# A change to a kernel

A Trainium2 kernel in Tile for eight cores. Each change is traced through the code before it is run; then its result is given, and at the end why.

## The inputs

From the reference program:

~~~python
D_MODEL = 1024
BATCH = 1
SEQ = 2048
DEPTH = 1
CHUNK = 64
EPS = 1e-6
HG_WIDTH = D_MODEL // 2
HG_DK = 128
HG_DV = 128
HG_HEADS = HG_WIDTH // HG_DK
RW_WIDTH = D_MODEL - HG_WIDTH
RW_HEAD = 64
RW_HEADS = RW_WIDTH // RW_HEAD
RW_DECAY_LORA = 64
RW_A_LORA = 64
RW_GATE_LORA = 128
RW_GN_EPS = 64e-5
HG_COLS = 4 * HG_WIDTH
RW_COLS = 3 * RW_WIDTH + RW_DECAY_LORA + RW_A_LORA + RW_GATE_LORA
IN_COLS = HG_COLS + RW_COLS
D_FF = ((8 * D_MODEL // 3 + 255) // 256) * 256
kernel_name = 'hymba_hgrn2_rwkv7_hybrid_block'
_drawn_inputs = setup_float32
def setup_float32(seed: int = 0) -> dict:
    key = jax.random.key(0)
    ks = jax.random.split(key, 24)
    f32 = jnp.float32
    nrm = lambda k, shape, s: jax.random.normal(k, shape, f32) * s
    return {
        'x': jax.random.normal(ks[0], (BATCH, SEQ, D_MODEL), f32),
        'norm1_w': 1.0 + nrm(ks[1], (DEPTH, D_MODEL), 0.05),
        'w_in': nrm(ks[2], (DEPTH, D_MODEL, IN_COLS), D_MODEL ** -0.5),
        'hg_lower_bounds': nrm(ks[3], (DEPTH + 1, HG_WIDTH), 0.1),
        'hg_norm_w': 1.0 + nrm(ks[4], (DEPTH, HG_WIDTH), 0.05),
        'rw_mix': jax.random.uniform(ks[5], (DEPTH, RW_COLS), f32),
        'rw_w0': jax.random.uniform(ks[6], (DEPTH, RW_WIDTH), f32, -5.0, -0.5),
        'rw_w2': nrm(ks[7], (DEPTH, RW_DECAY_LORA, RW_WIDTH), 0.1 * RW_DECAY_LORA ** -0.5),
        'rw_a0': nrm(ks[8], (DEPTH, RW_WIDTH), 0.5),
        'rw_a2': nrm(ks[9], (DEPTH, RW_A_LORA, RW_WIDTH), 0.5 * RW_A_LORA ** -0.5),
        'rw_g2': nrm(ks[10], (DEPTH, RW_GATE_LORA, RW_WIDTH), RW_GATE_LORA ** -0.5),
        'rw_k_k': 0.85 + nrm(ks[11], (DEPTH, RW_WIDTH), 0.05),
        'rw_k_a': 1.0 + nrm(ks[12], (DEPTH, RW_WIDTH), 0.05),
        'rw_r_k': nrm(ks[13], (DEPTH, RW_HEADS, RW_HEAD), 0.1),
        'rw_ln_w': 1.0 + nrm(ks[14], (DEPTH, RW_WIDTH), 0.05),
        'rw_ln_b': nrm(ks[15], (DEPTH, RW_WIDTH), 0.02),
        'w_out': nrm(ks[16], (DEPTH, D_MODEL, D_MODEL), D_MODEL ** -0.5),
        'norm2_w': 1.0 + nrm(ks[17], (DEPTH, D_MODEL), 0.05),
        'ffn_w1': nrm(ks[18], (DEPTH, D_MODEL, D_FF), D_MODEL ** -0.5),
        'ffn_w3': nrm(ks[19], (DEPTH, D_MODEL, D_FF), D_MODEL ** -0.5),
        'ffn_w2': nrm(ks[20], (DEPTH, D_FF, D_MODEL), D_FF ** -0.5),
        'final_norm_w': 1.0 + nrm(ks[21], (D_MODEL,), 0.05),
    }
def setup_float32(seed=0):
    import zlib
    import numpy as np
    out = dict(_drawn_inputs(seed))
    spreads = {}
    factors = {'hg_lower_bounds': 8.0,
     'hg_norm_w': 2.844,
     'rw_w2': 8.0,
     'rw_k_k': 3.921,
     'rw_k_a': 2.761,
     'rw_ln_w': 3.086,
     'rw_ln_b': 7.759,
     'norm2_w': 2.686}
    for name, (base, spread) in spreads.items():
        noise = np.random.default_rng([zlib.crc32(name.encode()), seed]).standard_normal(out[name].shape)
        drawn = base * np.exp(spread * noise) if base else spread * noise
        out[name] = __import__('jax').numpy.asarray(drawn.astype(out[name].dtype))
    for name, factor in factors.items():
        out[name] = (out[name] * factor).astype(out[name].dtype)
    return out
def setup_inputs():
    return {k: jnp.asarray(v).astype(jnp.bfloat16) for k, v in setup_float32(0).items()}
~~~

## The kernel

This version passes the check below.

~~~python
import itertools
import math
import ml_dtypes
import numpy as np
import concourse.bass as bass
from concourse import mybir
from concourse.libnrt import PhysicalAddress, get_dma_mask_from_physical, logical_to_physical_core_id
AF = mybir.ActivationFunctionType
OP = mybir.AluOpType
BF = mybir.dt.bfloat16
F32 = mybir.dt.float32
P = 128
GROUPS = [list(range(8))]
C0 = math.exp(-0.5)
EPS = 1e-6
GN_EPS = 64e-5
def input_shard_spec():
    return {}
def _consts():
    i = np.arange(P)
    eye = np.eye(P)
    blk = (i[:, None] // 64 == i[None, :] // 64).astype(np.float64)
    cols = [eye, blk, eye - blk / 64, blk / 64, np.full((P, P), 1 / 128.0)]
    s, t = (i % 64)[:, None], np.arange(64)[None, :]
    cols += [-(t > s).astype(np.float64), (t >= s).astype(np.float64)]
    cols.append((s == t).astype(np.float64))
    for b in (1, 2, 4, 8, 16, 32):
        cols.append((((t // b) % 2 == 1) & (s // b == t // b - 1)).astype(np.float64))
    return np.concatenate(cols, axis=1).astype(ml_dtypes.bfloat16)
def _select():
    sel = np.zeros((8, 16, 2))
    for c in range(8):
        if c > 0:
            sel[c, c - 1, 0] = 1
        sel[c, 7 + c, 1] = 1
    return sel.astype(ml_dtypes.bfloat16)
def kernel(tc, ins, outs):
    nc = tc.nc
    V, A, G, T = nc.vector, nc.scalar, nc.gpsimd, nc.tensor
    out = outs[0]
    pid = nc.partition_id()
    cdram = nc.inline_tensor(_consts(), name="consts_tab")
    sdram = nc.inline_tensor(_select(), name="select_tab")
    NCON = _consts().shape[1]
    const = tc.alloc_tile_pool(name="const", bufs=1)
    wst = tc.alloc_tile_pool(name="wst", bufs=4)
    main = tc.alloc_tile_pool(name="main", bufs=1)
    segp = tc.alloc_tile_pool(name="segp", bufs=2)
    tmp = tc.alloc_tile_pool(name="tmp", bufs=2)
    psa = tc.alloc_tile_pool(name="psa", bufs=3, space=bass.MemoryType.PSUM)
    psb = tc.alloc_tile_pool(name="psb", bufs=2, space=bass.MemoryType.PSUM)
    def behind(a, b):
        tc.add_manual_dep(a.ins, b.ins.name, mybir.DependencyInfo(mybir.DependencyClass.NoSync, mybir.DependencyReason.DATA), reason="order")
    phase = dict(pre=None, insts=[], ln=False, hg=True)
    def act(out_, in_, func, **kw):
        i = A.activation(out_, in_, func, **kw)
        if func not in (AF.Square, AF.Identity):
            if phase["pre"] is not None:
                behind(i, phase["pre"])
            phase["insts"].append(i)
        return i
    def table(name):
        p = A.preload_act_table_set(name)
        if phase["pre"] is not None:
            behind(p, phase["pre"])
        for i in phase["insts"]:
            behind(p, i)
        phase.update(pre=p, insts=[], ln="log" in name)
    def pa(s, shape, dt=F32, name="pa"):
        return psa.tile(shape, dt, tag=f"a{s}", name=name)
    def pb(shape, dt=F32, name="pb"):
        return psb.tile(shape, dt, tag="b", name=name)
    x = ins["x"][0]
    xs = [main.tile([P, 1024], BF, name=f"x{s}") for s in range(2)]
    xh = tmp.tile([16, 1024], BF, tag="k2", bufs=3, name="xh")
    con = const.tile([P, NCON], BF, name="con")
    sel = const.tile([16, 2], BF, name="sel")
    table("exp_and_others")
    nc.sync.dma_start(out=xs[0][:], in_=x[bass.ds(pid * 128, 128), :])
    nc.scalar.dma_start(out=xs[1][:], in_=x[bass.ds(pid * 128 + 1024, 128), :])
    nc.scalar.dma_start(out=con[:, 0:P], in_=cdram[:, 0:P])
    nc.sync.dma_start(out=xh[:], in_=x.rearrange("(c r) d -> c r d", r=128)[:, 127, :])
    nc.scalar.dma_start(out=sel[:], in_=sdram[bass.ds(pid, 1), :, :].rearrange("o r c -> (o r) c"))
    c_ = lambda k, n=1: con[:, k * P:(k + n) * P]
    ident, jones, cent, j64, hones = (c_(k) for k in range(5))
    h_ = lambda k, n=1: con[:, 5 * P + 64 * k:5 * P + 64 * (k + n)]
    mask_ar = h_(0, 2).rearrange("p (a t) -> p a t", a=2)
    hgm, id64 = h_(1), h_(2)
    levs = {b: h_(3 + k) for k, b in enumerate((1, 2, 4, 8, 16, 32))}
    def param_rows(tile, names, eng, off=0):
        for nm, r in names:
            ap = ins[nm]
            if nm == "rw_r_k":
                src = ap[0].rearrange("(j q) k -> j (q k)", q=2)
            elif nm == "hg_lower_bounds":
                src = ap.rearrange("l (r p) -> (l r) p", p=P)
            else:
                src = ap[0].rearrange("(r p) -> r p", p=P)
            eng.dma_start(out=tile[off:off + r, :], in_=src)
            off += r
    prow1 = const.tile([30, P], BF, name="prow1")
    prow2 = const.tile([40, P], BF, name="prow2")
    param_rows(prow1, [("norm1_w", 8), ("rw_mix", 14), ("rw_w0", 4), ("rw_a0", 4)], G)
    param_rows(prow2, [("norm2_w", 8), ("rw_k_k", 4), ("rw_k_a", 4), ("rw_r_k", 4)], G)
    w_in = ins["w_in"][0].rearrange("(k p) n -> p k n", p=P)
    def load_win(c0, n, parts=1):
        t = wst.tile([P, 8, 512], BF, tag="w", name="wchunk")
        m = n // parts
        for i in range(parts):
            nc.sync.dma_start(out=t[:, :, i * m:(i + 1) * m], in_=w_in[:, :, c0 + i * m:c0 + (i + 1) * m])
        return t
    HGC = 2048
    w_lin = load_win(HGC + 1536, 256)
    nc.scalar.dma_start(out=con[:, P:NCON], in_=cdram[:, P:NCON])
    w_k = load_win(HGC + 512, 512, 2)
    param_rows(prow2, [("rw_ln_w", 4), ("rw_ln_b", 4), ("hg_norm_w", 4), ("hg_lower_bounds", 8)], nc.sync, 20)
    w2p = const.tile([P, 512], BF, name="w2p")
    a2p = const.tile([P, 512], BF, name="a2p")
    g2s = const.tile([P, 512], BF, name="g2s")
    nc.scalar.dma_start(out=w2p[0:64, :], in_=ins["rw_w2"][0])
    nc.scalar.dma_start(out=a2p[64:128, :], in_=ins["rw_a2"][0])
    nc.scalar.dma_start(out=g2s[:], in_=ins["rw_g2"][0])
    nhalf = const.tile([P, 1], F32, name="nhalf")
    G.memset(nhalf[:], -0.5)
    c_eps = const.tile([P, 1], F32, name="c_eps")
    G.memset(c_eps[:], EPS)
    c_gn = const.tile([P, 1], F32, name="c_gn")
    G.memset(c_gn[:], GN_EPS)
    c_ln = const.tile([P, 1], F32, name="c_ln")
    G.memset(c_ln[:], 10.0 * math.log(2.0))
    c_lh = const.tile([P, 1], F32, name="c_lh")
    G.memset(c_lh[:], math.log(0.5))
    c_one = const.tile([P, 1], F32, name="c_one")
    G.memset(c_one[:], 1.0)
    prm = const.tile([P, 70], F32, name="prm")
    pp = pa(0, [P, 30], BF)
    T.transpose(pp[:], prow1[:], ident[0:30, 0:30])
    V.tensor_copy(prm[:, 0:30], pp[:])
    nw1, mix, a0h, w0h = prm[:, 0:8], prm[:, 8:22], prm[:, 26:30], prm[:, 22:26]
    nw2, kkw, kaw, rkw = prm[:, 30:38], prm[:, 38:42], prm[:, 42:46], prm[:, 46:50]
    lnw, lnb, hgn = prm[:, 50:54], prm[:, 54:58], prm[:, 58:62]
    omix = const.tile([P, 14], F32, name="omix")
    V.tensor_scalar(omix[:], mix, -1.0, 1.0, OP.mult, OP.add)
    V.tensor_scalar(prm[:, 22:30], prm[:, 22:30], 0.5, None, OP.mult)
    def rstd_of(src, n, name, pool=None):
        junk = (pool or tmp).tile([P, 1024], BF, tag="k2", bufs=1 if pool else 3, name="junk")
        ss = (pool or tmp).tile([P, 1], F32, tag="ss", bufs=2, name="ss")
        act(junk[0:n, :], src, AF.Square, accum_out=ss[0:n, :])
        ms = (pool or tmp).tile([P, 1], F32, tag="ms", bufs=2, name="ms")
        V.tensor_scalar(ms[0:n, :], ss[0:n, :], 1.0 / 1024, EPS, OP.mult, OP.add)
        rs = (pool or tmp).tile([P, 1], F32, tag="rs", bufs=2, name=name)
        if phase["ln"]:
            act(rs[0:n, :], ms[0:n, :], AF.Ln)
            act(rs[0:n, :], rs[0:n, :], AF.Exp, scale=-0.5)
        else:
            G.tensor_tensor(rs[0:n, :], ms[0:n, :], nhalf[0:n, :], OP.pow)
        return rs
    bc3 = lambda ap, n: ap.unsqueeze(2).to_broadcast([P, ap.shape[1], n])
    hT = main.tile([P, 8, 258], BF, name="hT")
    for s in range(2):
        rs = rstd_of(xs[s][:], P, "rs")
        xn = tmp.tile([P, 1024], BF, tag="k2", bufs=3, name="xn")
        V.tensor_scalar(xn[:], xs[s][:], rs[:], None, OP.mult)
        pt = pb([P, 8, 128], BF)
        for k in range(8):
            T.transpose(pt[:, k, :], xn[:, k * P:(k + 1) * P], ident)
        V.tensor_tensor(hT[:, :, 129 * s + 1:129 * s + 129], pt[:], bc3(nw1, 128), OP.mult)
    rs = rstd_of(xh[:], 16, "rsh")
    xhn = tmp.tile([16, 1024], BF, tag="k2", bufs=3, name="xhn")
    V.tensor_scalar(xhn[:], xh[:], rs[0:16, :], None, OP.mult)
    ph = pb([P, 8, 2])
    for k in range(8):
        T.matmul(ph[:, k, :], lhsT=xhn[:, k * P:(k + 1) * P], rhs=sel[:], start=True, stop=True)
    V.tensor_tensor(hT[:, :, 0:258:129], ph[:], bc3(nw1, 2), OP.mult)
    G.memset(w2p[64:128, :], 0.0)
    G.memset(a2p[0:64, :], 0.0)
    rs64 = const.tile([P, 1024], BF, name="rs64")
    G.memset(rs64[:], 1.0)
    G.memset(rs64[:].rearrange("p (a t) -> p a t", t=64)[:, :, 0:1], 0.0)
    last_mm, turn = [None], [0]
    def proj(w, c0, one_tag=False):
        turn[0] += 1
        ps = pa(0, [P, 258]) if one_tag and phase["hg"] else pb([P, 258]) if one_tag or turn[0] % 2 else pa(1, [P, 258])
        for k in range(8):
            last_mm[0] = T.matmul(ps[:], lhsT=w[:, k, c0:c0 + P], rhs=hT[:, k, :], start=k == 0, stop=k == 7)
        v = ps[:].rearrange("p (s t) -> p s t", s=2)
        return v[:, :, 1:129], v[:, :, 0:128]
    def shifted(w, c0, ct, dst, one_tag=False):
        cur, prev = proj(w, c0, one_tag)
        t1 = tmp.tile([P, 2, 128], F32, tag="f1", bufs=3, name="t1")
        act(t1[:], cur, AF.Identity, scale=omix[:, ct:ct + 1])
        V.scalar_tensor_tensor(dst, prev, mix[:, ct:ct + 1], t1[:], OP.mult, OP.add)
    big = lambda name, dt=BF: main.tile([P, 2, 4, 128], dt, name=name)
    b1 = lambda name, shape=(P, 2, 512), dt=BF: tmp.tile(list(shape), dt, tag="b2" if dt == BF else "f2", bufs=5 if dt == BF else 3, name=name)
    flat = lambda t: t.rearrange("p s j t -> p (s j t)")
    cn = lambda t: t.rearrange("p s j (n t) -> p (s j n) t", n=2)
    sgf, kf, qf, gn = big("sgf", F32), big("kf"), big("qf"), big("gn")
    vhg = main.tile([P, 2, 512], BF, name="vhg")
    sgm, aT, gT = big("sgm", F32), big("aT"), big("gT")
    kT, rT, vT = big("kT"), big("rT"), big("vT")
    lin = main.tile([P, 2, 128], BF, name="lin")
    l12 = tmp.tile([P, 2, 128], F32, tag="f1", bufs=3, name="l12")
    shifted(w_lin, 0, 12, l12[:])
    act(lin[0:64], l12[0:64], AF.Tanh)
    V.tensor_copy(lin[64:128], l12[64:128])
    dg = main.tile([P, 2, 128], BF, name="dg")
    l13 = tmp.tile([P, 2, 128], F32, tag="f1", bufs=3, name="l13")
    shifted(w_lin, 128, 13, l13[:])
    td = tmp.tile([P, 2, 128], F32, tag="f1", bufs=3, name="td")
    act(td[:], l13[:], AF.Tanh, scale=0.5)
    G.tensor_scalar(dg[:], td[:], 0.5, 0.5, OP.mult, OP.add)
    for j in range(4):
        ps = pb([P, 2, 2, 128])
        T.matmul(ps[:, 0], lhsT=w2p[:, j * P:(j + 1) * P], rhs=lin[:], start=True, stop=True)
        T.matmul(ps[:, 1], lhsT=a2p[:, j * P:(j + 1) * P], rhs=lin[:], start=True, stop=True)
        for k, (dst, b) in enumerate(((sgm, w0h), (aT, a0h))):
            ts = tmp.tile([P, 2, 128], F32, tag="f1", bufs=3, name="ts")
            act(ts[:], ps[:, k], AF.Tanh, scale=0.5, bias=b[:, j:j + 1])
            G.tensor_scalar(dst[:, :, j, :], ts[:], 0.5, 0.5, OP.mult, OP.add)
    def late_params():
        pp = pa(0, [P, 40], BF)
        with tc.issue_after(last_mm[0].ins):
            T.transpose(pp[:], prow2[:], ident[0:40, 0:40])
        V.tensor_copy(prm[:, 30:70], pp[:])
        V.tensor_scalar(oka[:], kaw, -1.0, 1.0, OP.mult, OP.add)
        V.tensor_sub(lb[:], prm[:, 62:66], prm[:, 66:70])
        act(lb[:], lb[:], AF.Tanh, scale=0.5)
        V.tensor_scalar(holb[:], lb[:], -0.25, 0.25, OP.mult, OP.add)
        V.tensor_scalar(hlb[:], lb[:], 0.25, 0.75, OP.mult, OP.add)
        V.tensor_scalar(hgnh[:], hgn, 0.5, None, OP.mult)
    oka, lb, holb, hlb, hgnh = (const.tile([P, 4], F32, name=n) for n in ("oka", "lb", "holb", "hlb", "hgnh"))
    def hg_proj():
        w = load_win(512, 512)
        yield
        for h in range(4):
            cur, _ = proj(w, h * P, True)
            t = tmp.tile([P, 2, 128], F32, tag="f1", bufs=3, name="sg")
            act(t[:], cur, AF.Tanh, scale=0.5)
            V.tensor_scalar(sgf[:, :, h, :], t[:], holb[:, h:h + 1], hlb[:, h:h + 1], OP.mult, OP.add)
            G.tensor_scalar(kf[:, :, h, :], sgf[:, :, h, :], -1.0, 1.0, OP.mult, OP.add)
            yield
        w = load_win(0, 512)
        for h in range(4):
            cur, _ = proj(w, h * P, True)
            t = tmp.tile([P, 2, 128], BF, tag="s1", bufs=8, name="sil")
            act(t[:], cur, AF.Tanh, scale=0.5)
            V.scalar_tensor_tensor(qf[:, :, h, :], t[:], 1.0, cur, OP.add, OP.mult)
            yield
        w = load_win(1024, 512)
        for s in range(2):
            ps = pb([P, 512])
            for k in range(8):
                T.matmul(ps[:], lhsT=hT[:, k, 129 * s + 1:129 * s + 129], rhs=w[:, k, :], start=k == 0, stop=k == 7)
            A.copy(vhg[:, s, :], ps[:])
            yield
    def gate_proj(w):
        gTw = late["gTw"] = main.tile([P, 2, 4, 128], BF, name="gTw", tag="rT")
        for j in range(4):
            ps = pa(1, [P, 2, 128])
            T.matmul(ps[:], lhsT=g2s[:, j * P:(j + 1) * P], rhs=dg[:], start=True, stop=True)
            A.copy(gT[:, :, j, :], ps[:])
            A.mul(gTw[:, :, j, :], ps[:], lnw[:, j:j + 1])
            yield
        pend = []
        for h in range(4):
            ps = pa(1, [P, 258])
            for k in range(8):
                T.matmul(ps[:], lhsT=w[:, k, h * P:(h + 1) * P], rhs=hT[:, k, :], start=k == 0, stop=k == 7)
                if k == 6 and pend:
                    V.scalar_tensor_tensor(*pend.pop(), OP.mult, OP.mult)
                if k < 7:
                    yield
            cur = ps[:].rearrange("p (s t) -> p s t", s=2)[:, :, 1:129]
            t = tmp.tile([P, 2, 128], F32, tag="f1", bufs=3, name="sil")
            V.tensor_scalar(t[:], cur, -80.0, None, OP.max)
            act(t[:], t[:], AF.Exp, scale=-1.0)
            act(t[:], t[:], AF.Ln, bias=c_one[:])
            act(t[:], t[:], AF.Exp, scale=-1.0)
            pend.append((gn[:, :, h, :], t[:], hgn[:, h:h + 1], cur))
            yield
        yield
        V.scalar_tensor_tensor(*pend.pop(), OP.mult, OP.mult)
    st = lambda name, shape, dt=BF, n=1: segp.tile(list(shape), dt, tag=name, name=name, bufs=n)
    bdsc = main.tile([P, 2, 4, 128], BF, name="bdsc")
    G.memset(bdsc[:], 0.0)
    hsnd = main.tile([P, 8, 2, 66], BF, name="hsnd")
    G.memset(hsnd[:, :, :, 65:66], 0.0)
    late = {}
    rs64f = rs64[:]
    heads = [(j, q) for j in range(4) for q in range(2)]
    H = lambda n: slice(64 * n, 64 * n + 64)
    hg = {}
    rw = [dict(), dict()]
    def hg_local():
        table("natural_log_exp_and_others")
        lf = b1("lf", (P, 2, 4, 128), F32)
        act(flat(lf[:]), flat(sgf[:]), AF.Ln)
        hb = b1("hb", (P, 2, 4, 128), F32)
        V.tensor_tensor_scan(flat(hb[:]), rs64f, flat(lf[:]), 0.0, OP.mult, OP.add)
        yield
        hbc = cn(hb[:])
        hc = b1("hc", (P, 2, 4, 128), F32)
        G.tensor_tensor(cn(hc[:]), hbc, hbc[:, :, 32:33].to_broadcast([P, 16, 64]), OP.subtract)
        ex, ex2 = b1("ex"), b1("ex2")
        fl3 = lambda t: t[:].rearrange("p s t -> p (s t)")
        act(fl3(ex), flat(hc[:]), AF.Exp, bias=c_lh[:])
        act(fl3(ex2), flat(hc[:]), AF.Exp, scale=-1.0)
        eref, elr, dec = (main.tile([P, 16], F32, name=n) for n in ("eref", "elr", "dec"))
        act(eref[:], hbc[:, :, 32], AF.Exp)
        act(elr[:], cn(hc[:])[:, :, 63], AF.Exp)
        act(dec[:], hbc[:, :, 63], AF.Exp)
        yield
        qe = main.tile([P, 2, 4, 128], BF, name="qe", tag="kT")
        ke = b1("ke", (P, 2, 4, 128))
        V.tensor_tensor(flat(ke[:]), fl3(ex2), flat(kf[:]), OP.mult)
        V.tensor_tensor(flat(qe[:]), fl3(ex), flat(qf[:]), OP.mult)
        keu = b1("keu", (P, 2, 4, 128))
        G.tensor_tensor(cn(keu[:]), cn(ke[:]), elr[:].unsqueeze(2).to_broadcast([P, 16, 64]), OP.mult)
        d4 = dec[:].rearrange("p (s h n) -> p s h n", s=2, h=4)
        for s in range(2):
            V.tensor_tensor(hsnd[:, :, s, 64:65].rearrange("p (h v) o -> p h v o", h=4), d4[:, s, :, 0:1].unsqueeze(2).to_broadcast([P, 4, 2, 1]),
                            d4[:, s, :, 1:2].unsqueeze(2).to_broadcast([P, 4, 2, 1]), OP.mult)
        yield
        u0s = []
        for s in range(2):
            ps = pb([P, 4, 64])
            for n in range(2):
                for h in range(4):
                    T.matmul(ps[H(n), h, :], lhsT=ke[:, s, h, H(n)], rhs=qe[:, s, h, H(n)], start=True, stop=True)
            for n in range(2):
                V.tensor_tensor(bdsc[H(n), s, :, H(n)], ps[H(n)], hgm[H(n)].unsqueeze(1).to_broadcast([64, 4, 64]), OP.mult)
            pst = pb([P, 4, 128], BF)
            for h in range(4):
                T.transpose(pst[:, h, :], keu[:, s, h, :], ident)
            ket = tmp.tile([P, 4, 128], BF, tag="s1", bufs=8, name="ket")
            A.copy(ket[:], pst[:])
            yield
            u0 = main.tile([P, 4, 128], BF, name=f"u0_{s}")
            for n in range(2):
                ps = pb([P, 4, 128])
                for h in range(4):
                    T.matmul(ps[:, h], lhsT=ket[H(n), h, :], rhs=vhg[H(n), s, h * P:(h + 1) * P], start=True, stop=True)
                if n == 0:
                    A.copy(u0[:], ps[:])
                else:
                    for h in range(4):
                        V.scalar_tensor_tensor(hsnd[:, 2 * h:2 * h + 2, s, 0:64], u0[:, h, :].rearrange("p (v c) -> p v c", v=2),
                                               dec[:, s * 8 + h * 2 + 1:s * 8 + h * 2 + 2], ps[:, h].rearrange("p (v c) -> p v c", v=2), OP.mult, OP.add)
                yield
            u0s.append(u0)
        eh = main.tile([P, 16], BF, name="eh")
        e2v = lambda t: t[:].rearrange("p (m n) -> p m n", n=2)
        V.tensor_copy(e2v(eh)[:, :, 0], e2v(eref)[:, :, 0])
        V.tensor_tensor(e2v(eh)[:, :, 1], e2v(dec)[:, :, 0], e2v(eref)[:, :, 1], OP.mult)
        for s in range(2):
            G.tensor_tensor(u0s[s][:], u0s[s][:], eref[:].rearrange("p (s h n) -> p s h n", s=2, h=4)[:, s, :, 1:2].to_broadcast([P, 4, 128]), OP.mult)
        yield
        hg.update(eh=eh, qe=qe, u0=u0s)
    def a2a(dst, src):
        with tc.collective(replica_groups=GROUPS, shared_outs=[dst], sems=1) as cc:
            (sem,) = cc.sems
            inc = cc.remote_dma_broadcast_einops(dst, src, remote_sem=sem, rearrange="R P S F -> S P R F")
            cc.wait_inc(sem, inc, acquire=[dst])
    def hg_exchange():
        hrcv = late["hrcv"] = main.tile([P, 8, 2, 66], BF, name="hrcv", tag="aT")
        a2a(hrcv[:].rearrange("p c s f -> p c (s f)"), hsnd[:].rearrange("p c s f -> p c (s f)"))
    def hg_chain():
        HST = late["HST"] = main.tile([P, 8, 2, 64], BF, name="HST", tag="kf")
        hrcv = late["hrcv"]
        V.memset(HST[:, 0, 0, :], 0.0)
        for k in range(15):
            c, s, c1, s1 = k % 8, k // 8, (k + 1) % 8, (k + 1) // 8
            V.scalar_tensor_tensor(HST[:, c1, s1, :], HST[:, c, s, :], hrcv[:, c, s, 64:65], hrcv[:, c, s, 0:64], OP.mult, OP.add)
            yield
    def hg_return():
        HST, hin = late["HST"], main.tile([P, 8, 2, 64], BF, name="hin", tag="qf")
        late["hin"] = hin
        a2a(hin[:].rearrange("p c s f -> p c (s f)"), HST[:].rearrange("p c s f -> p c (s f)"))
    kraw, kp = big("kraw"), big("kp")
    ew = {}
    def rw_decay():
        cw = b1("cw", (P, 2, 4, 128), F32)
        V.tensor_tensor_scan(flat(cw[:]), rs64f, flat(sgm[:]), 0.0, OP.mult, OP.add)
        cwc = b1("cwc", (P, 2, 4, 128), F32)
        cwv = cn(cw[:])
        V.tensor_tensor(cn(cwc[:]), cwv, cwv[:, :, 31:32].to_broadcast([P, 16, 64]), OP.subtract)
        cwx = b1("cwx", (P, 2, 4, 128), F32)
        G.tensor_tensor(flat(cwx[:]), flat(cwc[:]), flat(sgm[:]), OP.subtract)
        yield
        e1, e2, e3 = (main.tile([P, 2, 4, 128], BF, name=n) for n in ("e1", "e2", "e3"))
        emid, wc = (main.tile([P, 16], BF, name=n) for n in ("emid", "wc"))
        act(flat(e1[:]), flat(cwc[:]), AF.Exp, scale=-C0)
        act(flat(e3[:]), flat(cwc[:]), AF.Exp, scale=C0)
        act(flat(e2[:]), flat(cwx[:]), AF.Exp, scale=-C0)
        act(emid[:], cwv[:, :, 31], AF.Exp, scale=-C0)
        act(wc[:], cwv[:, :, 63], AF.Exp, scale=-C0)
        dgw = main.tile([P, 2, 4, 128], BF, name="dgw")
        G.tensor_tensor(cn(dgw[:]), id64.unsqueeze(1).to_broadcast([P, 16, 64]), wc[:].unsqueeze(2).to_broadcast([P, 16, 64]), OP.mult)
        ew.update(e1=e1, e2=e2, e3=e3, emid=emid, dgw=dgw)
        yield
    def rw_keys():
        for j in range(4):
            V.tensor_scalar(kraw[:, :, j, :], kT[:, :, j, :], kkw[:, j:j + 1], None, OP.mult)
        sq = b1("sq", (P, 2, 4, 128))
        sqi = act(flat(sq[:]), flat(kraw[:]), AF.Square)
        nrm, inv, kkn, bb = b1("nrm", (P, 2, 512), F32), b1("inv"), b1("kkn"), b1("bb")
        for s in range(2):
            ps = pa(s, [P, 512])
            T.matmul(ps[:], lhsT=jones, rhs=sq[:, s].rearrange("p j t -> p (j t)"), start=True, stop=True)
            V.tensor_scalar(nrm[:, s, :], ps[:], 1e-24, None, OP.max)
        yield
        table("natural_log_exp_and_others")
        behind(phase["pre"], sqi)
        for s in range(2):
            act(nrm[:, s, :], nrm[:, s, :], AF.Ln, scale=float(2 ** 20))
            act(inv[:, s, :], nrm[:, s, :], AF.Exp, scale=-0.5, bias=c_ln[:])
        table("exp_and_others")
        b16 = main.tile([P, 4, 2, 2, 512], BF, name="b16", tag="rcv")
        arr, btk, btu, aru = (b16[:, k] for k in range(4))
        sj = lambda t, s: t[:, s].rearrange("p j t -> p (j t)")
        e1l = cn(ew["e1"][:])[:, :, 63]
        for j in range(4):
            V.tensor_scalar(kp[:, :, j, :], aT[:, :, j, :], kaw[:, j:j + 1], oka[:, j:j + 1], OP.mult, OP.add)
        V.tensor_tensor(flat(kp[:]), flat(kp[:]), flat(kT[:]), OP.mult)
        yield
        for s in range(2):
            V.tensor_tensor(kkn[:, s, :], sj(kraw, s), inv[:, s, :], OP.mult)
            V.tensor_tensor(bb[:, s, :], kkn[:, s, :], sj(aT, s), OP.mult)
            V.tensor_tensor(arr[:, s, 0, :], kkn[:, s, :], sj(ew["e2"], s), OP.mult)
            V.tensor_tensor(btk[:, s, 0, :], bb[:, s, :], sj(ew["e3"], s), OP.mult)
            V.tensor_tensor(btk[:, s, 1, :], sj(kp, s), sj(ew["e3"], s), OP.mult)
            G.tensor_tensor(btu[:, s].rearrange("p a (m t) -> p a m t", t=64), btk[:, s].rearrange("p a (m t) -> p a m t", t=64),
                            e1l[:, 8 * s:8 * s + 8].unsqueeze(1).unsqueeze(3).to_broadcast([P, 2, 8, 64]), OP.mult)
            yield
        ew.update(arr=arr, btk=btk, aru=aru, btu=btu)
    def rw_recep():
        arr, aru = ew["arr"], ew["aru"]
        for s in range(2):
            V.tensor_tensor(arr[:, s, 1, :], rT[:, s].rearrange("p j t -> p (j t)"), ew["e1"][:, s].rearrange("p j t -> p (j t)"), OP.mult)
            G.tensor_tensor(aru[:, s].rearrange("p a (m t) -> p a m t", t=64), arr[:, s].rearrange("p a (m t) -> p a m t", t=64),
                            ew["emid"][:, 8 * s:8 * s + 8].unsqueeze(1).unsqueeze(3).to_broadcast([P, 2, 8, 64]), OP.mult)
            yield
        brk = ew["brk"] = main.tile([P, 2, 4, 128], BF, name="brk", tag="kraw")
        V.tensor_tensor(flat(brk[:]), flat(rT[:]), flat(kp[:]), OP.mult)
        for j in range(4):
            V.tensor_scalar(brk[:, :, j, :], brk[:, :, j, :], rkw[:, j:j + 1], None, OP.mult)
        yield
    def tokmajor(s, src, dst, scale=None):
        ps = pa(s, [P, 4, 128], BF)
        for j in range(4):
            T.transpose(ps[:, j, :], src[:, j * P:(j + 1) * P], ident)
        pv = ps[:].rearrange("p j (q k) -> p (j q) k", q=2)
        if scale is None:
            A.copy(dst, pv)
        else:
            A.mul(dst, pv, scale)
    def rw_local(s):
        d = rw[s]
        arr, btk = ew["arr"][:, s], ew["btk"][:, s]
        AB, AK = st(f"AB{s}", (P, 8, 2, 64)), st(f"AK{s}", (P, 8, 2, 64))
        mbc = mask_ar.unsqueeze(1).to_broadcast([P, 4, 2, 64])
        def score(k, dst):
            for q in range(2):
                ps = pa(s, [P, 4, 2, 64])
                for j in range(4):
                    for n in range(2):
                        c = slice(j * P + 64 * n, j * P + 64 * n + 64)
                        T.matmul(ps[H(n), j], lhsT=btk[H(q), k, c], rhs=arr[H(q), :, c], start=True, stop=True)
                V.tensor_tensor(dst[:, q::2], ps[:], mbc, OP.mult)
        score(0, AB)
        yield
        mt = AB[:, :, 0, :]
        bcl = lambda m: m.unsqueeze(1).to_broadcast([P, 8, 64])
        mb = {}
        for b in (1, 2, 4, 8, 16, 32):
            mb[b] = tmp.tile([P, 8, 64], BF, tag=f"mb{s}" if b > 1 else f"Y{s}", bufs=5 if b > 1 else 2, name="mb")
        V.tensor_tensor(mb[1][:], mt, bcl(levs[1]), OP.mult)
        Tt = tmp.tile([P, 8, 64], BF, tag=f"Tt{s}", bufs=2, name="Tt")
        V.tensor_tensor(Tt[:], mb[1][:], bcl(id64), OP.add)
        V.tensor_tensor(mb[2][:], mt, bcl(levs[2]), OP.mult)
        V.tensor_tensor(mb[4][:], mt, bcl(levs[4]), OP.mult)
        for b in (8, 16, 32):
            G.tensor_tensor(mb[b][:], mt, bcl(levs[b]), OP.mult)
        ps = pa(s, [P, 8, 64])
        for h in range(8):
            for n in range(2):
                T.matmul(ps[H(n), h], lhsT=Tt[H(n), h, :], rhs=ident[H(n), H(n)], start=True, stop=True)
        Tm = tmp.tile([P, 8, 64], BF, tag=f"Tm{s}", bufs=2, name="Tm")
        A.copy(Tm[:], ps[:])
        yield
        fl = lambda t: t[:].rearrange("p h t -> p (h t)")
        for b in (2, 4, 8, 16, 32):
            ps = pa(s, [P, 8, 64])
            for h in range(8):
                for n in range(2):
                    T.matmul(ps[H(n), h], lhsT=mb[b][H(n), h, :], rhs=Tm[H(n), h, :], start=True, stop=True)
            Y = tmp.tile([P, 8, 64], BF, tag=f"Y{s}", bufs=2, name="Y")
            A.copy(Y[:], ps[:])
            if b == 4:
                score(1, AK)
            yield
            ps = pa(s, [P, 8, 64])
            for n in range(2):
                T.matmul(ps[H(n)], lhsT=ident[H(n), H(n)], rhs=Tt[H(n)], start=True, stop=False)
            for h in range(8):
                for n in range(2):
                    T.matmul(ps[H(n), h], lhsT=Y[H(n), h, :], rhs=Tt[H(n), h, :], start=False, stop=h == 7)
            Ttn = tmp.tile([P, 8, 64], BF, tag=f"Tt{s}", bufs=2, name="Tt")
            A.copy(Ttn[:], ps[:])
            if b < 32:
                ps = pa(s, [P, 8, 64])
                for h in range(8):
                    for n in range(2):
                        T.matmul(ps[H(n), h], lhsT=Tt[H(n), h, :], rhs=Y[H(n), h, :], start=True, stop=True)
                Tmn = tmp.tile([P, 8, 64], BF, tag=f"Tm{s}", bufs=2, name="Tm")
                V.tensor_tensor(Tmn[:], ps[:], Tm[:], OP.add)
                Tm = Tmn
            Tt = Ttn
            yield
            if b == 2:
                vt, rtk = st(f"vt{s}", (P, 8, 64)), st(f"rtk{s}", (P, 8, 64))
                bht, kht = st(f"bht{s}", (P, 8, 64)), st(f"kht{s}", (P, 8, 64))
                x0 = segp.tile([P, 8, 128], BF, name="x0", tag=f"snd{s}", bufs=1)
                tokmajor(s, vT[:, s].rearrange("p j t -> p (j t)"), vt[:])
                tokmajor(s, ew["aru"][:, s, 0], x0[:, :, 0:64], -1.0)
            if b == 4:
                tokmajor(s, ew["btu"][:, s, 0], bht[:])
                ps = pa(s, [P, 8, 64])
                for h in range(8):
                    for n in range(2):
                        T.matmul(ps[H(n), h], lhsT=AK[H(n), h, 0, :], rhs=vt[H(n), h, :], start=True, stop=True)
                A.copy(x0[:, :, 64:128], ps[:])
            if b == 8:
                tokmajor(s, ew["btu"][:, s, 1], kht[:])
            if b == 16:
                tokmajor(s, ew["aru"][:, s, 1], rtk[:])
        pq = st(f"pq{s}", (P, 8, 128))
        for hh in (0, 4):
            ps = pa(s, [P, 4, 128])
            for h in range(4):
                for n in range(2):
                    T.matmul(ps[H(n), h], lhsT=Tt[H(n), hh + h, :], rhs=x0[H(n), hh + h, :], start=True, stop=True)
            (A.copy if hh == 0 else V.tensor_copy)(pq[:, hh:hh + 4, :], ps[:])
        yield
        snd = segp.tile([P, 8, 192], BF, name="snd", tag=f"snd{s}", bufs=1)
        V.memset(snd[0:64, :, 128:192], 0.0)
        ps = pa(s, [P, 8, 64])
        dv = ew["dgw"][:, s].rearrange("p j (n t) -> p j n t", n=2)
        for q in range(2):
            for n in range(2):
                T.matmul(ps[H(n), q::2, :], lhsT=ident[:, H(q)], rhs=dv[:, :, n, :], start=True, stop=False)
            for j in range(4):
                for n in range(2):
                    h = 2 * j + q
                    T.matmul(ps[H(n), h], lhsT=pq[H(n), h, 0:64], rhs=bht[H(n), h, :], start=False, stop=j == 3)
        A.copy(snd[:, :, 0:64], ps[:])
        yield
        ps = pa(s, [P, 8, 64])
        for h in range(8):
            for n in range(2):
                T.matmul(ps[H(1 - n), h], lhsT=bht[H(n), h, :], rhs=pq[H(n), h, 64:128], start=True, stop=False)
                T.matmul(ps[H(1 - n), h], lhsT=kht[H(n), h, :], rhs=vt[H(n), h, :], start=False, stop=True)
        V.tensor_copy(snd[:, :, 64:128], ps[:])
        yield
        ps = pa(s, [P, 8, 64])
        for q in range(2):
            T.matmul(ps[64:128, q::2, :], lhsT=ident[:, H(q)], rhs=dv[:, :, 0, :], start=True, stop=False)
            for j in range(4):
                h = 2 * j + q
                T.matmul(ps[64:128, h], lhsT=bht[0:64, h, :], rhs=pq[0:64, h, 0:64], start=False, stop=j == 3)
        A.copy(snd[64:128, :, 128:192], ps[64:128])
        d["snd"] = snd
        yield
        ps = pa(s, [P, 8, 64])
        for h in range(8):
            for n in range(2):
                T.matmul(ps[H(n), h], lhsT=pq[H(n), h, 0:64], rhs=AB[H(n), h, 1, :], start=True, stop=False)
                T.matmul(ps[H(n), h], lhsT=rtk[H(n), h, :], rhs=ident[H(n), H(n)], start=False, stop=True)
        rh = segp.tile([P, 8, 64], BF, name="rh", tag=f"bht{s}", bufs=1)
        A.copy(rh[:], ps[:])
        yield
        ps = pa(s, [P, 512])
        T.matmul(ps[:], lhsT=jones, rhs=ew["brk"][:, s].rearrange("p j t -> p (j t)"), start=True, stop=True)
        bv = st(f"bv{s}", (P, 4, 128))
        V.tensor_tensor(bv[:], ps[:].rearrange("p (a t) -> p a t", a=4), vT[:, s], OP.mult)
        d.update(rh=rh, bv=bv, pq=pq, AB=AB, AK=AK, vt=vt)
        yield
    ST = [main.tile([P, 9, 64], BF, name=f"ST{s}") for s in range(2)]
    def rw_exchange(s):
        rcv = st(f"rcv{s}", (P, 8, 192))
        a2a(rcv[:], rw[s]["snd"][:])
        rw[s]["rcv"] = rcv
    def rw_chain(s):
        rcv = rw[s]["rcv"]
        lo, hi = slice(0, 64), slice(64, 128)
        if s == 0:
            V.memset(ST[0][lo, 0, :], 0.0)
        pm, pn = pa(s, [P, 8, 64]), pa(s, [P, 8, 64])
        for c in range(8):
            T.matmul(pn[lo, c], lhsT=rcv[hi, c, 0:64], rhs=rcv[hi, c, 64:128], start=True, stop=True)
        for c in range(8):
            T.matmul(pm[lo, c], lhsT=rcv[hi, c, 128:192], rhs=rcv[hi, c, 0:64], start=True, stop=True)
        B2 = tmp.tile([P, 8, 64], BF, tag="s1", bufs=8, name="B2")
        V.tensor_tensor(B2[lo], pn[lo], rcv[lo, :, 64:128], OP.add)
        M2 = tmp.tile([P, 8, 64], BF, tag="s1", bufs=8, name="M2")
        A.copy(M2[lo], pm[lo])
        yield "pairs"
        ps = pb([P, 8, 64])
        for c in range(8 if s == 0 else 7):
            T.matmul(ps[lo, c], lhsT=M2[lo, c, :], rhs=ST[s][lo, c, :], start=True, stop=True)
            V.tensor_tensor(ST[s][lo, c + 1, :], ps[lo, c], B2[lo, c, :], OP.add)
            if c == 7:
                V.tensor_copy(ST[1][lo, 0, :], ST[0][lo, 8, :])
            yield
        px = pa(s, [P, 8, 64])
        for c in range(8):
            T.matmul(px[hi, c], lhsT=rcv[lo, c, 0:64], rhs=ST[s][lo, c, :], start=True, stop=True)
        V.tensor_tensor(ST[s][hi, 0:8, :], px[hi], rcv[hi, :, 64:128], OP.add)
        yield
    def rw_return(s):
        hst = segp.tile([P, 8, 64], BF, name="hst", tag=f"rtk{s}", bufs=1)
        a2a(hst[:], ST[s][:, 0:8, :])
        rw[s]["hst"] = hst
    oTs = [main.tile([P, 8, 128], BF, name=f"oT{s}", tag=f"e{s + 2}") for s in range(2)]
    fl = lambda ap: ap.rearrange("p a t -> p (a t)")
    s1 = lambda name: tmp.tile([P, 4, 128], BF, tag="s1", bufs=8, name=name)
    def hg_finish(s):
        oT = oTs[s]
        eh = hg["eh"][:].rearrange("p (s h n) -> p s h n", s=2, h=4)[:, s]
        h4 = late["hin"][:, :, s, :].rearrange("p (h v) c -> p h v c", v=2)
        sts = [s1("s0"), s1("s1")]
        for n in range(2):
            (G if s == 0 else V).tensor_tensor(sts[n][:].rearrange("p h (v c) -> p h v c", v=2), h4, eh[:, :, n:n + 1].unsqueeze(3).to_broadcast([P, 4, 2, 64]), OP.mult)
        yield
        a0_, a1_ = sts
        po = pa(s, [P, 4, 128])
        for h in range(4):
            T.matmul(po[:, h], lhsT=vhg[:, s, h * P:(h + 1) * P], rhs=bdsc[:, s, h, :], start=True, stop=False)
            T.matmul(po[:, h, 0:64], lhsT=a0_[:, h, :], rhs=hg["qe"][:, s, h, 0:64], start=False, stop=False)
            T.matmul(po[:, h, 64:128], lhsT=hg["u0"][s][:, h, :], rhs=hg["qe"][:, s, h, 64:128], start=False, stop=False)
            T.matmul(po[:, h, 64:128], lhsT=a1_[:, h, :], rhs=hg["qe"][:, s, h, 64:128], start=False, stop=True)
            if h < 3:
                yield
        sq = s1("osq")
        act(sq[:], po[:], AF.Square)
        yield
        pm = pa(s, [P, 512])
        T.matmul(pm[:], lhsT=hones, rhs=fl(sq[:]), start=True, stop=True)
        l1 = b1("l1", (P, 512), F32)
        act(l1[:], pm[:], AF.Ln, bias=c_eps[:])
        yield
        os_ = s1("os")
        V.tensor_tensor(os_[:], po[:], gn[:, s], OP.mult)
        r1 = s1("r1")
        act(fl(r1[:]), l1[:], AF.Exp, scale=-0.5)
        yield
        V.tensor_tensor(oT[:, 0:4, :], os_[:], r1[:], OP.mult)
        yield
    def rw_gates(s):
        bv = rw[s]["bv"]
        for j in range(4):
            V.scalar_tensor_tensor(bv[:, j, :], bv[:, j, :], lnb[:, j:j + 1], gT[:, s, j, :], OP.add, OP.mult)
            if j % 2:
                yield
    def rw_finish(s):
        d, oT = rw[s], oTs[s]
        y = s1("y")
        for n in range(2):
            py = pa(s, [P, 4, 64])
            for h, (j, q) in enumerate(heads):
                T.matmul(py[H(q), j], lhsT=d["pq"][H(n), h, 64:128], rhs=d["AB"][H(n), h, 1, :], start=True, stop=False)
                T.matmul(py[H(q), j], lhsT=d["vt"][H(n), h, :], rhs=d["AK"][H(n), h, 1, :], start=False, stop=False)
                T.matmul(py[H(q), j], lhsT=d["hst"][H(n), h, :], rhs=d["rh"][H(n), h, :], start=False, stop=True)
            (A.copy if n + s == 0 else V.tensor_copy)(y[:, :, H(n)], py[:])
            if n == 0:
                yield
        yield
        pc = pa(s, [P, 512])
        T.matmul(pc[:], lhsT=cent, rhs=fl(y[:]), start=True, stop=True)
        sq2 = s1("osq2")
        act(fl(sq2[:]), pc[:], AF.Square)
        yield
        pv = pa(s, [P, 512])
        T.matmul(pv[:], lhsT=j64, rhs=fl(sq2[:]), start=True, stop=True)
        yc = s1("yc")
        V.tensor_tensor(fl(yc[:]), pc[:], late["gTw"][:, s].rearrange("p a t -> p (a t)"), OP.mult)
        l2 = b1("l2", (P, 512), F32)
        act(l2[:], pv[:], AF.Ln, bias=c_gn[:])
        yield
        r2 = s1("r2")
        act(fl(r2[:]), l2[:], AF.Exp, scale=-0.5)
        yield
        V.tensor_tensor(yc[:], yc[:], r2[:], OP.mult)
        V.tensor_tensor(oT[:, 4:8, :], yc[:], d["bv"][:], OP.add)
        yield
    def out_proj(s):
        d, oT = rw[s], oTs[s]
        x1 = main.tile([P, 1024], F32, name=f"x1_{s}", tag=("sgm", "sgf")[s])
        d["x1"] = x1
        pso = [pb([P, 512]) if s == 0 else pa(0, [P, 512]) for n in range(2)]
        for kk in (4, 0):
            for n in range(2):
                if kk == 4:
                    T.matmul(pso[n][:], lhsT=ident, rhs=xs[s][:, n * 512:(n + 1) * 512], start=True, stop=False)
                for k in range(kk, kk + 4):
                    T.matmul(pso[n][:], lhsT=oT[:, k, :], rhs=wout[n][:, k, :], start=False, stop=k == 3)
                if kk == 4:
                    yield
        yield
        ss2 = [tmp.tile([P, 1], F32, tag=f"ssq{n}", bufs=2, name="ssq") for n in range(2)]
        junk = tmp.tile([P, 1024], BF, tag="k2", bufs=3, name="junk")
        for n in range(2):
            act(junk[:, n * 512:(n + 1) * 512], pso[n][:], AF.Square, accum_out=ss2[n][:])
        ms = tmp.tile([P, 1], F32, tag="ms", bufs=2, name="ms")
        V.tensor_tensor(ms[:], ss2[0][:], ss2[1][:], OP.add)
        yield
        rs = tmp.tile([P, 1], F32, tag="rs", bufs=2, name="rs2")
        act(rs[:], ms[:], AF.Ln, scale=1.0 / 1024, bias=c_eps[:])
        act(rs[:], rs[:], AF.Exp, scale=-0.5)
        yield
        xn = tmp.tile([P, 1024], BF, tag="k2", bufs=3, name="xn2")
        V.tensor_scalar(xn[:, 0:512], pso[0][:], rs[:], None, OP.mult)
        act(xn[:, 512:1024], pso[1][:], AF.Identity, scale=rs[:])
        yield
        for g in range(2):
            pt = pa(g, [P, 4, 128], BF)
            for k in range(4):
                T.transpose(pt[:, k, :], xn[:, (4 * g + k) * P:(4 * g + k + 1) * P], ident)
            V.tensor_tensor(h2[:, 4 * g:4 * g + 4, s * P:(s + 1) * P], pt[:], bc3(nw2[:, 4 * g:4 * g + 4], 128), OP.mult)
        yield
        for n in range(2):
            (A.copy if n == 0 else V.tensor_copy)(x1[:, n * 512:(n + 1) * 512], pso[n][:])
        yield
    w2v = ins["ffn_w2"][0].rearrange("(f p) n -> p f n", p=P)
    w1v = ins["ffn_w1"][0].rearrange("(k p) n -> p k n", p=P)
    w3v = ins["ffn_w3"][0].rearrange("(k p) n -> p k n", p=P)
    def gather_store(cc, s, ga, fo):
        phys = lambda lg, arm: logical_to_physical_core_id(lg, arm.node_id_4, trn_type="TRN2")
        sem = cc.sems[s]
        for arm in tc.SwitchCoreId([mybir.EngineType.Pool, mybir.EngineType.SP], n=128):
            r = arm.logical % 8
            root = phys(arm.logical - r, arm)
            to = PhysicalAddress.from_phys(root)
            masks = [get_dma_mask_from_physical(phys(arm.logical - r + k, arm), root) for k in range(8)]
            cc.remote_dma(ga[:, r, :], fo[:], remote_sem=sem, pid=to.pnc, routing_id=to.rid, dma_engine_mask=masks[r])
            if r == 0:
                cc.wait_inc(sem, sum(m.bit_count() for m in masks), acquire=[ga[:]])
                nc.sync.dma_start(out=out[0, s * 1024:(s + 1) * 1024, :].rearrange("(r p) f -> p r f", p=P), in_=ga[:])
    hid = main.tile([P, 22, 256], BF, name="hid", tag="rcv")
    up = {}
    def ffn_load(f0):
        m = min(4, 22 - f0) * P
        for nm, v in (("a", w1v), ("b", w3v)):
            t = up[f0, nm] = wst.tile([P, 8, 512], BF, tag="w", name="wup")
            nc.sync.dma_start(out=t[:, :, 0:m], in_=v[:, :, f0 * P:f0 * P + m])
    def ffn_first(s):
        ps = up["ps", s] = [pa(1, [P, 4, 128]) if s == 0 else pb([P, 4, 128]) for nm in range(2)]
        for f in range(4):
            for pt, nm in zip(ps, "ab"):
                for k in range(8):
                    T.matmul(pt[:, f], lhsT=up[0, nm][:, k, f * P:(f + 1) * P], rhs=h2[:, k, s * P:(s + 1) * P], start=k == 0, stop=k == 7)
            yield
    def ffn_first_gate(s, pool):
        p1, p3 = up["ps", s]
        sl = pool.tile([P, 4, 128], BF, tag="sl", bufs=2, name="sl")
        act(sl[:], p1[:], AF.Silu)
        V.tensor_tensor(hid[:, 0:4, s * P:(s + 1) * P], p3[:], sl[:], OP.mult)
    def ffn():
        tmp.release()
        segp.release()
        ff = tc.alloc_tile_pool(name="ff", bufs=1)
        fw = main.tile([P, 1024], BF, name="fw", tag="kp")
        ga = [ff.tile([P, 8, 1024], BF, name=f"ga{s}") for s in range(2)]
        w2s = [ff.tile([P, 4 if i < 5 else 2, 1024], BF, name=f"w2c{i}") for i in range(6)]
        ffn_load(4)
        for _ in ffn_first(1):
            pass
        for s in range(2):
            ffn_first_gate(s, ff)
        for f0 in range(4, 22, 4):
            nf = min(4, 22 - f0)
            if f0 + 4 < 22:
                ffn_load(f0 + 4)
            for g in range(0, nf, 2):
                p1, p3 = pa(0, [P, 2, 256]), pa(1, [P, 2, 256])
                for pt, wt in ((p1, up[f0, "a"]), (p3, up[f0, "b"])):
                    for f in range(2):
                        for k in range(8):
                            T.matmul(pt[:, f], lhsT=wt[:, k, (g + f) * P:(g + f + 1) * P], rhs=h2[:, k, :], start=k == 0, stop=k == 7)
                sl = ff.tile([P, 2, 256], BF, tag="sl", bufs=2, name="sl")
                act(sl[:], p1[:], AF.Silu)
                V.tensor_tensor(hid[:, f0 + g:f0 + g + 2, :], p3[:], sl[:], OP.mult)
        for f0 in range(0, 22, 4):
            nf = min(4, 22 - f0)
            nc.sync.dma_start(out=w2s[f0 // 4][:, 0:nf, :], in_=w2v[:, f0:f0 + nf, :])
        nc.sync.dma_start(out=fw[:], in_=ins["final_norm_w"][:].unsqueeze(0).to_broadcast([P, 1024]))
        with tc.collective(replica_groups=GROUPS, shared_outs=[g[:] for g in ga], sems=2) as cc:
            for s in range(2):
                x1, fo = rw[s]["x1"], ff.tile([P, 1024], BF, name="fo", tag=("fo", "k2")[s], bufs=1)
                xw = wst.tile([P, 1024], F32, name="xw", tag="w")
                ms = None
                for c in ((slice(0, 512), slice(512, 1024)), (slice(0, 512), slice(512, 768), slice(768, 1024)))[s]:
                    m = c.stop - c.start
                    pd = pa(s, [P, m], name="pd")
                    for f in range(22):
                        T.matmul(pd[:], lhsT=hid[:, f, s * P:(s + 1) * P], rhs=w2s[f // 4][:, f % 4, c], start=f == 0, stop=f == 21)
                    V.tensor_tensor(x1[:, c], x1[:, c], pd[:], OP.add)
                    junk = ff.tile([P, 512], BF, tag="junk", bufs=2, name="junk")
                    ss = ff.tile([P, 1], F32, tag="ssq", bufs=3, name="ssq")
                    act(junk[:, 0:m], x1[:, c], AF.Square, accum_out=ss[:])
                    V.tensor_tensor(xw[:, c], x1[:, c], fw[:, c], OP.mult)
                    nm = ff.tile([P, 1], F32, tag="ms", bufs=3, name="ms")
                    V.tensor_scalar(nm[:], ss[:], 1.0 / 1024, EPS if ms is None else ms[:], OP.mult, OP.add)
                    ms = nm
                rs = ff.tile([P, 1], F32, tag="rs", bufs=2, name="rs3")
                G.tensor_tensor(rs[:], ms[:], nhalf[:], OP.pow)
                V.tensor_scalar(fo[:, 0:576], xw[:, 0:576], rs[:], None, OP.mult)
                act(fo[:, 576:1024], xw[:, 576:1024], AF.Identity, scale=rs[:])
                gather_store(cc, s, ga[s], fo)
        ff.release()
    h2 = main.tile([P, 8, 256], BF, name="h2", tag="hT")
    def drain(*gens):
        gens = list(gens)
        while gens:
            for g in list(gens):
                if next(g, "end") == "end":
                    gens.remove(g)
    def step(g, n=1):
        for _ in range(n):
            if next(g, "end") == "end":
                return False
        return True
    side, hgp = rw_decay(), hg_proj()
    w_r = load_win(HGC, 512)
    step(hgp)
    for w, dst, ct in ((w_k, kT, 4), (w_r, rT, 0)):
        for j in range(4):
            shifted(w, j * P, ct + j, dst[:, :, j, :])
            if ct == 4 and j == 0:
                late_params()
            step(side)
            if ct == 4 and j or ct != 4:
                step(hgp)
        if ct == 4:
            side = itertools.chain(rw_keys(), side)
            w_v = load_win(HGC + 1024, 512)
    while step(side):
        pass
    side = rw_recep()
    step(side)
    phase["hg"] = False
    g0, g1, hgl = rw_local(0), rw_local(1), itertools.chain(hgp, hg_local())
    for j in range(4):
        step(g0)
        if j > 1:
            step(g1)
        shifted(w_v, j * P, 8 + j, vT[:, :, j, :], True)
        step(side)
    for _ in range(9):
        step(g0)
        step(g1)
        step(hgl)
    step(g0, 3)
    rw_exchange(0)
    step(g1)
    step(hgl)
    step(g1)
    while step(hgl):
        pass
    while step(g0):
        pass
    hg_exchange()
    w_g = load_win(1536, 512)
    wov = ins["w_out"][0].rearrange("(k p) n -> p k n", p=P)
    wout = []
    for n in range(2):
        t = wst.tile([P, 8, 512], BF, tag="w", name="woutc")
        nc.sync.dma_start(out=t[:], in_=wov[:, :, n * 512:(n + 1) * 512])
        wout.append(t)
    ffn_load(0)
    with tc.manual_schedule(engines={mybir.EngineType.PE, mybir.EngineType.DVE, mybir.EngineType.Activation}):
        c0, hc, gp = rw_chain(0), hg_chain(), gate_proj(w_g)
        step(c0)
        for _ in range(3):
            step(g1)
            step(c0)
        rw_exchange(1)
        for _ in range(2):
            step(g1)
            step(c0), step(hc)
        while step(g1):
            pass
        c1 = rw_chain(1)
        step(hc), step(gp), step(c0), step(hc), step(gp), step(c0), step(hc), step(gp)
        step(c1)
        step(c0), step(hc)
        step(c1)
        while step(c0):
            pass
        rw_return(0)
        gate = itertools.chain(rw_gates(0), rw_gates(1))
        step(hc), step(gp)
        while step(c1):
            step(hc, 2), step(gp, 2)
        while step(hc):
            pass
        hg_return()
        rw_return(1)
        f0, f1, h0, h1 = rw_finish(0), rw_finish(1), hg_finish(0), hg_finish(1)
        o0, o1, u0 = out_proj(0), out_proj(1), ffn_first(0)
        step(h0)
        step(f0), step(gp, 2), step(f0), step(gp, 4), step(gate), step(f0), step(gp, 4), step(gate), step(f0), step(gp, 4), step(f0)
        step(gate), step(gp, 4), step(gate)
        for g in (f1, h0, h0, h0, f1, h0):
            step(g), step(gp)
        for g in (f0, f1, o0, h1, h0, f1, o0, h1, h1, h1, h1, h0, f1, h1, h0, f1, h1, o1, o1, h1,
                  o0, o0, o0, o1, o0, o0, o1, o1, u0, o1, u0, o1, u0):
            step(g)
        drain(f0, h0, h1, f1)
        drain(u0, o0, o1)
        table("silu_and_others")
    ffn()
    for p in (psb, psa, main, wst, const):
        p.release()
~~~

## The check

Each version is built for the chip and then run in the instruction-level simulator with its race detector on. The run must end, and the outputs must be finite and agree with the reference within bounds. A version can fail by a data race, a semaphore race, a deadlock, NaN or inf, wrong values, a read of memory that it has not written, or a refusal by the build. The simulator fills memory that was never written with NaN and refuses most reads of bytes that still belong to an earlier tile. Tile gives a tile its slot at its first write; tiles of one tag take their slots in the order in which the code first writes them, while other ready work may be reordered; a deadlock over slots is found when the kernel is built.

## Change 1, to the kernel above

~~~diff
--- before.py
+++ after.py
@@ -913,8 +913,8 @@
         step(gate), step(gp, 4), step(gate)
         for g in (f1, h0, h0, h0, f1, h0):
             step(g), step(gp)
-        for g in (f0, f1, o0, h1, h0, f1, o0, h1, h1, h1, h1, h0, f1, h1, h0, f1, h1, o1, o1, h1,
-                  o0, o0, o0, o1, o0, o0, o1, o1, u0, o1, u0, o1, u0):
+        for g in (f0, f1, h1, h0, f1, h1, h1, h1, h1, o0, h0, f1, o0, h1, h0, f1, h1, o0, o1, o1, h1,
+                  o0, o0, o0, u0, o1, o0, o0, u0, o1, o1, u0, o1, u0, o1, u0):
             step(g)
         drain(f0, h0, h1, f1)
         drain(u0, o0, o1)
~~~

### Trace

1. The only hunk reorders the step list after the `gp` loop. The first `o0` moves from position 3 to 10, the second to 13, the third to 18, so `o0` runs later against `h1`, and `u0` steps move up among the last `o0`/`o1` steps. Touched: PSUM tags `a0`, `a1`, `b`; the `s1`, `k2`, `f2` tags; `oTs`, `x1`, `h2`. No shape, index or collective changes.

2. Entry state. `step(h0)` gives h0=1. The `f0` calls give f0=5. The six-pair loop gives f1=2, h0=5, and the four `gate` calls finish `bv` for both halves. `gp` has taken 18 + 18 steps before that loop, and needs 38 in all; its last `pend.pop()` read therefore falls inside the loop.

3. Unrolled new list: f0 6, f1 3, h1 1, h0 6, f1 4, h1 2-5, o0 1, h0 7, f1 5, o0 2, h1 6, h0 8, f1 6, h1 7, o0 3, o1 1, o1 2, h1 8, o0 4, 5, 6, u0 1, o1 3, o0 7, 8, u0 2, o1 4, 5, u0 3, o1 6, u0 4, o1 7, u0 5.

4. Does `out_proj` read `oT` too soon? o0 1 and 2 read `oT[:, 4:8]` of half 0, written at f0 6. o0 3 reads `oT[:, 0:4]`, written at h0 8. o1 1 follows f1 6, and o1 3 follows h1 8. Every writer precedes its reader.

5. Could the slots of `a0` (three) run out in the manual order? f0's `pv` is read at step 4. h0's `po` is read last at h0 7 by `V.tensor_tensor(os_[:], po[:], gn[:, s], OP.mult)`, and `pm` at h0 6. o1 1 then takes two for `pso`, held until o1 8. The third serves `pt` at o0 7 and o1 7 in turn, each read in its own step.

6. Tag `a1` (three): f1 3 takes `pc`; f1 4 takes `pv` and reads both; h1 2 takes `po`, h1 6 `pm`, both finished by h1 7. u0 1 takes two for `up["ps", s]`, held into `ffn`, leaving one for `pt` at o0 7 and o1 7. Tag `b` holds o0's two `pso` from o0 1 to o0 8, and no other `pb` is traced between. No slot cycle arises here.

7. Tag `s1` has eight buffers. The first eight are s0, s1, y, osq2, yc, r2 of half 0, y of f1 and osq of h0. The ninth, osq2 of f1, reuses a slot already free, and h1's s0, s1 follow tiles of half 0 already dead. Then yc of f1, osq of h1, os and r1 of h0, r2 of f1 take slots whose earlier tiles were each read before. `f2` has three: l2 and l1 of half 0 are read by f0 5 and h0 7, while l2 of f1 and l1 of h1 follow. No shortage.

8. Does `ffn_first(0)` read `h2` after it is written? Its first step issues `rhs=h2[:, k, s * P:(s + 1) * P]` for columns 0:128, f=0. The writer of those columns is `V.tensor_tensor(h2[:, 4 * g:4 * g + 4, s * P:(s + 1) * P], pt[:], ...)` in `out_proj(0)`.

9. Which step holds that write? The yields of `out_proj` are: n=0 at kk=4 (1), n=1 at kk=4 (2), after kk=0 (3), squares (4), `rs` (5), `xn2` (6), transposes and `h2` (7), `x1` (8). Before the change, o0 had reached 7 when the first `u0` came. Now the run `o0, o0, o0, u0` covers 4, 5, 6, and u0 1 comes with `xn2` computed but `h2` untouched; o0 7 comes two entries later.

10. Could anything else have filled `h2`? It is created as `main.tile([P, 8, 256], BF, name="h2", tag="hT")`, and its only writer is `out_proj`. o1 7 comes later and writes columns 128:256. The tag's one slot last belonged to `hT`. So the sixteen matmuls of u0 1 read a tile with no write before them. Dependencies follow the traced order: the later write can only be ordered after this read, so Tile has no producer for the read to await, and the PE order is fixed by `manual_schedule` anyway.

11. Weighing: slots, `oT` and `s1` order close. The certain fault is the u0 1 read of `h2` ahead of its first write, on every schedule. The forecast is a read of never-written memory or of bytes still belonging to `hT`; a build-time stall over the slotless tile is the lesser alternative.

Verdict before the run: it reads memory that it has not written, or goes out of bounds (chance of passing: 3 in 100).

### Result

The version read memory that it had not written, or went out of bounds.

~~~text
concourse.bass_interp.WorkerFailure: Worker process crashed during simulation: 1 (exit code 1), 2 (exit code 1), 3 (exit code 1), 4 (exit code 1), 5 (exit code 1), 6 (exit code 1), 7 (exit code 1), 8 (exit code 1)
Worker 1 raised RuntimeError: Attempt to read data for sbuf tensor h2_337 (id: 83) accessed memory that's potentially conflicting with
- hT_178 (line 159, id: 26)
(The other workers' errors are in this exception's `raised`, and on stderr.)
~~~

## Trying a fix

Steps 9 and 10 found it: u0 1 reads `h2_337` (id 83) while its bytes still belong to `hT_178` (line 159, id 26), as Worker 1 reports. A repair must put the first `u0` entry behind the seventh `o0` entry.

~~~diff
--- before.py
+++ after.py
@@ -915,5 +915,5 @@
             step(g), step(gp)
         for g in (f0, f1, h1, h0, f1, h1, h1, h1, h1, o0, h0, f1, o0, h1, h0, f1, h1, o0, o1, o1, h1,
-                  o0, o0, o0, u0, o1, o0, o0, u0, o1, o1, u0, o1, u0, o1, u0):
+                  o0, o0, o0, o1, o0, u0, o0, u0, o1, o1, u0, o1, u0, o1, u0):
             step(g)
         drain(f0, h0, h1, f1)
~~~

Now o0 7 writes columns 0:128 of `h2` before u0 1 reads them, and all other moves of the change stay. The `a1` tile of o0 7 is read in its own step; u0 1 then holds two of three slots, leaving one for o1 7. Tag `b` still holds only the two `pso` tiles until o0 8. The left risk is a fault in the moved `o0` steps hidden behind the first, which the slot counts make unlikely. Chance of passing: 94 in 100.

The patched version passed the check.

The run confirms that `o0` 7 ahead of `u0` 1 clears the check (the patched version was not run on a chip). The patch cures the fault: it moves one `u0` entry two places later and adds no further order. It gives up only that part of the advance, for `u0` 1 still follows `o1` 3, where the first kernel had it after `o1` 5. No other printed step list needs mending.

## Why change 1 failed

The rule is the check's own: for most reads, this matmul's among them, a tile's bytes may be read only after a write under that tile's name. A write traced later cannot produce what an earlier read needs, and `manual_schedule` keeps the tensor engine in traced order. The passing kernel was protected by its list alone, in which seven `o0` entries precede the first `u0`.

A chip would be harmed too (not run): by the code, the first FFN block would multiply old bytes.

The trace in hindsight. The cause was reached. Steps 8 to 10 decided it and hold. The result settles step 11's doubt: a program was built and the simulator refused the read, so no slot stall came first.

False words, none touching the finding. Step 1, "so `o0` runs later": the third `o0` moves from position 21 to 18, earlier. Nor does the hunk only reorder: the list grows from 33 to 36 entries, with one more `o0` and two more `u0`. Step 5, "o1 1 then takes two": by slot at first write, `pso[1]` is first written in `o1` step 2, so one each. Step 6, "two `pso` from o0 1": likewise the second from `o0` step 2. The patched version passed, which agrees with the slot counts once these are corrected.

To carry over. When a hand-written list of generator steps is reordered, count each producer's yields up to the step holding the write, and compare with its entries before the consumer's first read, especially for a tile that reuses another's tag.
